# A change to a kernel

A Trainium2 kernel in raw Bass. Each change is traced through the code before it is run; then its result is given, and at the end why.

## The inputs

From the reference program:

~~~python
D_MODEL = 1024
BATCH = 1
SEQ = 1024
DEPTH = 1
DEC_BATCH = 8
DEC_SEQ = 1
PAST_LEN = 2048
PAGE_SIZE = 128
MLA_HEADS = 8
MLA_Q_RANK = 256
MLA_KV_RANK = 128
MLA_NOPE_DIM = 64
MLA_ROPE_DIM = 32
MLA_V_DIM = 64
MLA_LATENT = MLA_KV_RANK + MLA_ROPE_DIM
DIL_PATTERNS = ((128, 1), (512, 4), (2048, 16))
DIL_GROUP_HEADS = 4
DIL_HEADS = DIL_GROUP_HEADS * len(DIL_PATTERNS)
DIL_HEAD_DIM = 64
D_FF = 2816
ROPE_THETA = 10000.0
RMS_EPS = 1e-6
Q_BLOCK = 128
N_BRANCHES = 2
IN_SPLITS = (MLA_Q_RANK, MLA_KV_RANK, MLA_ROPE_DIM,
             DIL_HEADS * DIL_HEAD_DIM, DIL_HEADS * DIL_HEAD_DIM, DIL_HEADS * DIL_HEAD_DIM,
             N_BRANCHES * D_MODEL)
IN_COLS = sum(IN_SPLITS)
kernel_name = "mla_dilated_gated_macaron_step"
~~~

The reference program's inputs, by name, type and shape:

~~~text
x_prompt: float32 [1, 1024, 1024]
x_sample: float32 [8, 1, 1024]
cache_mla: float32 [1, 160, 128, 160]
cache_win0: float32 [1, 8, 128, 2, 4, 64]
cache_win1: float32 [1, 8, 512, 2, 4, 64]
cache_win2: float32 [1, 8, 2048, 2, 4, 64]
page_table: int32 [8, 16]
norm_ffn1: float32 [1, 1024]
ffn1_w_gate: float32 [1, 1024, 2816]
ffn1_w_up: float32 [1, 1024, 2816]
ffn1_w_down: float32 [1, 2816, 1024]
norm_mix: float32 [1, 1024]
w_in: float32 [1, 1024, 4768]
b_gate: float32 [1, 2048]
mla_q_norm: float32 [1, 256]
mla_kv_norm: float32 [1, 128]
mla_w_uq: float32 [1, 256, 768]
mla_w_uk: float32 [1, 128, 8, 64]
mla_w_uv: float32 [1, 128, 8, 64]
w_o_mla: float32 [1, 512, 1024]
w_o_dil: float32 [1, 256, 1024]
w_out: float32 [1, 1024, 1024]
norm_ffn2: float32 [1, 1024]
ffn2_w_gate: float32 [1, 1024, 2816]
ffn2_w_up: float32 [1, 1024, 2816]
ffn2_w_down: float32 [1, 2816, 1024]
norm_final: float32 [1024]
~~~

## The kernel

This version passes the check below. Parts that the changes do not touch are left out, as marked.

~~~python
from contextlib import ExitStack
import numpy as np
import concourse.bass as bass
from concourse import mybir
F32 = mybir.dt.float32
F32R = mybir.dt.float32r
BF16 = mybir.dt.bfloat16
U16 = mybir.dt.uint16
I32 = mybir.dt.int32
ALU = mybir.AluOpType
ACT = mybir.ActivationFunctionType
AX = mybir.AxisListType.X
P = 128
# ... lines 14 to 17 left out
TOK = SEQ + NS
# ... lines 19 to 29 left out
HD = 64
STRIDE = [1, 4, 8]
SLOT_HEAD = [0, 2, 1, 3]
MH = 8
# ... lines 34 to 36 left out
DSCALE = float(HD ** -0.5)
# ... lines 38 to 67 left out
def build(nc, io):
    with ExitStack() as ctx:
# ... lines 70 to 87 left out
        st_rden = sb("st_rden", [P, 8])
# ... lines 89 to 142 left out
        probs = [at(61568, "probs0", [P, 1024]), at(74304, "probs1", [P, 1024])]
        om_hi = at(82560, "om_hi", [P, 4, TOK], F32R)
        om_lo = at(99072, "om_lo", [P, 4, TOK], F32R)
# ... lines 146 to 153 left out
        wukT = at(74496, "wukT", [64, MH * P])
        wuv = at(78592, "wuv", [P, MH * 64])
# ... lines 156 to 169 left out
        u_d = at(73984, "u_d", [NS * GH, 3, NG * HD])
        n_d = at(76288, "n_d", [NS * GH, 16])
        qk_n = at(76352, "qk_n", [NS * GH, NG * HD])
# ... lines 173 to 194 left out
        ps = ctx.enter_context(nc.psum_tensor("ps", [P, 8, 512], F32))
# ... lines 196 to 254 left out
        pT_ready = sem("pT_ready")
        pT_even = sem("pT_even")
        pT_odd = sem("pT_odd")
        pv_ready = sem("pv_ready")
        rden_done = sem("rden_done")
        p_scaled = sem("p_scaled")
        om_hi_done = sem("om_hi_done")
        om_done = sem("om_done")
        dec_landed = sem("dec_landed")
# ... lines 264 to 342 left out
        def prev_tile(g, n):
            return (g == 0 and n > 0) or (g == 1 and n % 2 == 1)
        def n_act_read(c, t):
            if c < 2:
                return 2 * t + c + 1
            return 3 * (c if c < 3 else c - 1) + t + 1
        def n_dve_read(c, t):
            return 3 * (c - 4) + t + 1
        N_VST = [4 + 2 * NG, 4]
        def n_rope_add(e):
            return 4 * (e // 3) + e % 3 + 1 + (e % 3 == 2)
        STEPS = [(h, n) for n in range(8) for h in range(2)]
        PT_GROUPS = []
        for s, (h, n) in enumerate(STEPS):
            for a in range(0, n + 1, 4):
                PT_GROUPS.append((s, a, min(4, n + 1 - a)))
        GROUP_OF = [[g for g, gr in enumerate(PT_GROUPS) if gr[0] == s] for s in range(16)]
        assert len(PT_GROUPS) == 24
        N_MLA = 64
        OM_MLA, OM_ALL = 16, 18
        def pj_act_count(j):
            return 9 * (j // 10) + min(j % 10 + 1, 9)
        def pj_dve_count(j):
            return 9 * (j // 10) + (8 if j % 10 == 8 else min(j % 10 + 1, 9))
        def pT_done(k):
            last = GROUP_OF[4 * (k % 4) + 3][-1] + 1
            return 12 * (k // 4) + (last + 1) // 2, 12 * (k // 4) + last // 2
        def filler(S):
            i, s = divmod(S, 16)
            j = None
# ... lines 373 to 382 stand in the diff
            _, k, kbs = filler(S)
            return k if k is not None and kbs[-1] == 2 * (k % 4) + 1 else None
        def latent_slot(b):
            return (b + NS // 2) % NS
        GSTEPS = [(g, n) for g in range(NG) for n in range(8)]
        V_SLOT = [U_V % RING, (U_V + 1) % RING, (U_V + 2) % RING, (U_V + 3) % RING]
        def by_sequence(z):
            return z.rearrange("p (b x) -> p b x", x=136)[:, :, 0:MH].rearrange("p b h -> p h b")
        DD_N, DD_T, DD_X, DD_P, DD_LAST = 8, 9, 10, 11, 12
        DD_PARTS = {DD_LAST: range(0, 3), DD_LAST + 2: range(3, 6), DD_LAST + 4: range(6, NS)}
        DD_S = [ps[0:32, 6, 256:384], ps[0:32, 6, 384:512], ps[0:32, 7, 256:384]]
        win_in = [io["cache_win0"], io["cache_win1"], io["cache_win2"]]
        win_out = [io["win0_out"], io["win1_out"], io["win2_out"]]
        block = ctx.enter_context(nc.Block())
        @block.sync
        def _(sp):
            def load_unit(n, s):
                sp.dma_start(raw[:, s], io["wstream"][bass.ds(n, 1)].rearrange("a p c -> p (a c)")
# ... lines 401 to 405 left out
            def load_x(t, chunks=slice(0, KD), landed=None):
                sp.dma_start(x[:, chunks, tile(t)], io["xT"].rearrange("m p t -> p m t")[:, chunks, tile(t)]
# ... lines 408 to 410 left out
            sp.dma_start(ones[:], io["ones"]).then_inc(norm_const_landed, 16)
            sp.dma_start(gains[:], io["gains"]).then_inc(norm_const_landed, 16)
# ... lines 413 to 416 left out
            for dst, src in ((ident, "ident"), (identb.bitcast(U16), "identb"), (masks.bitcast(U16), "masks"),
                             (rope_m, "rope_m"), (rope_c, "rope_c"), (rope_s, "rope_s"), (seq_mask, "seq_mask"),
                             (pages, "pages")):
                sp.dma_start(dst[:], io[src]).then_inc(const_landed, 16)
# ... lines 421 to 423 left out
            for part in ((0, N2A), (N2A, N2)):
# ... lines 425 to 429 left out
                if part[0] == 0:
                    sp.wait_ge(down_evac, 2 + 24 * NPAIR)
                    sp.dma_start(io["x_mid"], x[:].rearrange("p m t -> p (m t)")).then_inc(x_kept, 16)
# ... lines 433 to 437 left out
            sp.wait_ge(rope_add, 4 * 12)
            sp.wait_ge(v_ready, 9)
            sp.dma_start(pw_raw[:], io["pairw"][0]).then_inc(pw_landed, 16)
            sp.wait_ge(proj_ready, 96)
            for p in range(4):
                if p < 3:
                    sp.wait_ge(pw_split, p + 1)
                    sp.dma_start(pw_raw[:], io["pairw"][p + 1]).then_inc(pw_landed, 16)
                if p == 2:
                    sp.wait_ge(pj_ready, 40)
                with sp.Fori(0, NPG) as j:
                    for k in range(2):
                        page = sp.value_load(pages[0:1, bass.ds(2 * j + (2 * NPG * p + k), 1)], min_val=0,
                                             max_val=io["cache_mla"].shape[1] - 1)
                        sp.dma_start(latn[:, bass.ds(2 * j + (NPG * latent_slot(2 * p) + k), 1), :],
# ... lines 453 to 460 stand in the diff
                s = STRIDE[g]
                sp.dma_start(v_g[g % 2][:].rearrange("p (r b) c -> p r b c", r=s),
                             io["v_nat"][:, g * 256:(g + 1) * 256].rearrange("(b p r) c -> p r b c", p=P, r=s)
                             ).then_inc(g_landed[g % 2], 16)
            for s in range(3):
                sp.wait_ge(stored[s], 16 * 4)
            for s in range(2):
                sp.wait_ge(v_stored[s], 16 * N_VST[s])
            load_group(0)
            sp.wait_ge(snat_stored, 16 * 10)
            sp.wait_ge(latn_read, NS)
            for b in range(NS):
                sp.dma_start(q_b[:, b], io["q_nat"][b:b + 1].to_broadcast([P, NG * 256])).then_inc(kvd_landed[b], 16)
                for g, (w, d) in enumerate(GROUPS):
                    sp.dma_start(kv_d[:, g, b], win_in[g][b].rearrange("(i d) k h e -> d i (k h e)", d=d)[0]
                                 ).then_inc(kvd_landed[b], 16)
                if b == 1:
                    sp.wait_ge(om_done, OM_ALL)
                    for k, name in enumerate(("q_rows", "k_rows", "v_rows")):
                        sp.dma_start(u_d[:, k], io[name]).then_inc(qd_landed, 16)
                    load_group(1)
            def load_records(g):
                for k in range(NREC):
                    sp.wait_ge(rec_stored[k], 16 * (3 if g == 2 else 2))
                sp.dma_start(recs[:, g], io["rec"][g].rearrange("(n p) c -> p n c", p=P)).then_inc(recs_landed, 16)
            for s, (g, n) in enumerate(GSTEPS):
# ... lines 487 to 493 left out
                sp.dma_start(io["rec"][g][group_tile(g, n)], rec[:, s % NREC]).then_inc(rec_stored[s % NREC], 16)
# ... lines 495 to 497 left out
                if s == DD_LAST + 8:
                    for m in range(EARLY):
                        sp.dma_start(gate_a[m][:], io["gates"][m]).then_inc(ga_landed, 16)
# ... lines 501 to 509 left out
            for m in range(KD):
                for t in range(NT):
# ... lines 512 to 514 left out
                    sp.dma_start(sgt[:, j % 2, :, 0:TILES[t][1]],
                                 io["gates"].rearrange("(a m) p t -> m p a t", a=2)[m][:, :, tile(t)]
# ... lines 517 to 523 left out
                sp.dma_start(x[:, m], io["x_mid"][:, m * TOK:(m + 1) * TOK]).then_inc(x_back, 16)
# ... lines 525 to 540 left out
            for t in range(NT):
                sp.wait_ge(xn_done, 3 * 24 + KD * (t + 1))
                sp.dma_start(io["yT"].rearrange("m p t -> p m t")[:, :, tile(t)], x[:, :, tile(t)]
# ... lines 544 to 548 left out
        def _(pool):
# ... lines 550 to 614 left out
            for b in range(NS):
# ... lines 616 to 618 left out
                nc.gpsimd.tensor_tensor(qk_d[:, b % 2], kv_d[:, :, b, 0:256],
                                        q_b[:, b].rearrange("p (g c) -> p g c", g=NG), ALU.mult).then_inc(dd_pool, 1)
# ... lines 621 to 626 left out
        def _(pe):
            mm = nc.tensor.matmul
            def mm3(out, wh, wl, xh, xl, start, stop):
                a = mm(out, wh, xh, start=start, stop=False)
                mm(out, wh, xl, start=False, stop=False)
                return a, mm(out, wl, xh, start=False, stop=stop)
            def norm(q, t):
# ... lines 634 to 636 left out
                mm(ps[:, t, 0:TILES[t][1]], ones[:], acc[:, tile(t)], start=True, stop=True).then_inc(ss_ready, 1)
# ... lines 638 to 721 left out
            def mm3_tokens(out, k, cols, wh, wl, start, stop):
                a = mm(out, u_hi[:, k, cols], wh, start=start, stop=False)
                mm(out, u_lo[:, k, cols], wh, start=False, stop=False)
                return a, mm(out, u_hi[:, k, cols], wl, start=False, stop=stop)
            for i in range(9):
                cols = slice(i * P, i * P + P) if i < 8 else slice(TOK - P, TOK)
                out01, out2 = ps[:, 6 + i % 2, :], ps[:, 4 + i % 2, 0:256]
                def both(k0, k1):
                    for k in range(k0, k1):
# ... lines 731 to 733 left out
                        a, b = mm3_tokens(out01, k, cols, w_hi[:, V_SLOT[k // 2], part], w_lo[:, V_SLOT[k // 2], part],
# ... lines 735 to 737 left out
                def third():
                    if i == 0:
                        pe.wait_ge(split_done, U_V + 5)
                    for k in range(KD):
                        part = slice((k % 4) * 256, (k % 4) * 256 + 256)
                        a, b = mm3_tokens(out2, k, cols, wv_hi[:, k // 4, part], wv_lo[:, k // 4, part],
# ... lines 744 to 751 left out
                if i == 0:
# ... lines 753 to 755 left out
                    for k in range(6, KD):
                        part = slice((k % 2) * 512, (k % 2) * 512 + 512)
                        _, last = mm3_tokens(out01, k, cols, w_hi[:, V_SLOT[3], part], w_lo[:, V_SLOT[3], part],
# ... lines 759 to 763 left out
                if i == 3:
                    pe.wait_ge(small_sq, 3)
                    for t in range(NT):
                        mm(ps[:, t, 0:TILES[t][1]], ones[:], stage[:, 0, tile(t)], start=True, stop=False)
                        mm(ps[:, t, 0:TILES[t][1]], ones[:], stage[:, 1, tile(t)], start=False, stop=True
                           ).then_inc(small_ss, 1)
                if i in (3, 5):
                    for t in range(1) if i == 3 else range(1, NT):
                        if t > 0:
                            pe.wait_ge(small_std, t)
                        mm(ps[:, (3, 0, 1)[t], 0:TILES[t][1]], ones[:], stage[:, 2, tile(t)], start=True, stop=True
# ... lines 775 to 792 left out
            def projection(j, bank):
# ... lines 794 to 800 left out
                elif e < 8:
                    h, t = divmod(e - 2, NT)
                    for k in range(2):
                        cols = slice((2 * h + k) * P, (2 * h + k + 1) * P)
                        _, last = mm3(ps[:, bank, 0:TILES[t][1]], pw_hi[:, cols], pw_lo[:, cols],
                                      cq_hi[:, k, tile(t)], cq_lo[:, k, tile(t)], k == 0, k == 1)
                else:
                    for n in range(4):
                        out = ps[:, bank, n * P:(n + 1) * P]
                        cols = slice((4 * (e - 8) + n) * P, (4 * (e - 8) + n + 1) * P)
                        mm(out, ckv_hi[:, cols], pw_hi[:, 640:768], start=True, stop=False)
                        mm(out, ckv_lo[:, cols], pw_hi[:, 640:768], start=False, stop=False)
                        last = mm(out, ckv_hi[:, cols], pw_lo[:, 640:768], start=False, stop=True)
                last.then_inc(pj_ready, 1)
            def scores(S):
                i, s = divmod(S, 16)
                h, n = STEPS[s]
# ... lines 818 to 823 left out
                for a in range(0, n + 1, 4):
# ... lines 825 to 827 left out
                    last = mm(ps[:, bank, 0:w], qT[i % 2][h][:, n * P:(n + 1) * P], kT[i % 2][h][:, a * P:a * P + w],
                              start=True, stop=not diag)
                    if diag:
                        last = mm(ps[:, bank, w - P:w], identb[:], masks[:, P:2 * P], start=False, stop=True)
                last.then_inc(scores_ready, 1)
            def transposes(S):
                i, s = divmod(S, 16)
                pe.wait_ge(p_scaled, S + 1)
                for gr in GROUP_OF[s]:
                    _, a, w = PT_GROUPS[gr]
                    if 24 * i + gr >= 2:
                        pe.wait_ge(pT_odd if gr % 2 else pT_even, 12 * i + gr // 2)
                    for k in range(w):
                        last = nc.tensor.transpose(ps[:, 4 + gr % 2, k * P:(k + 1) * P],
                                                   probs[S % 2][:, (a + k) * P:(a + k + 1) * P], ident[:])
                    last.then_inc(pT_ready, 1)
            def values(k, kbs):
                i, g = divmod(k, 4)
                if kbs[0] == 0:
                    even, odd = pT_done(k)
                    pe.wait_ge(pT_even, even)
                    pe.wait_ge(pT_odd, odd)
                    pe.wait_ge(pj_act, pj_act_count(10 * i + 9))
                    pe.wait_ge(pj_dve, pj_dve_count(10 * i + 9))
                    if k >= 2:
                        pe.wait_ge(om_done, k - 1)
                for kb in kbs:
                    c0 = P if kb == 2 * g + 1 else 0
                    for h in range(2):
                        last = mm(ps[h * HD:(h + 1) * HD, 6, (k % 2) * 256 + c0:(k % 2) * 256 + 256],
                                  v_pair[i % 2][:, kb, h * HD:(h + 1) * HD], probsT[k % 2][:, h, kb, c0:256],
                                  start=kb == 0, stop=kb == 2 * g + 1, skip_group_check=True)
                if kbs[-1] == 2 * g + 1:
                    last.then_inc(pv_ready, 1)
            for j in range(10):
                if 2 <= j < 8:
                    pe.wait_ge(act_read, A0 + 42 + (j - 2) + 1)
                if j == 8:
                    pe.wait_ge(pj_act, pj_act_count(1))
                    pe.wait_ge(pj_dve, pj_dve_count(1))
                projection(j, 6 + j if j < 2 else j - 2)
            scores(0)
            for S in range(N_MLA):
                if S < N_MLA - 1:
                    scores(S + 1)
                j, k, kbs = filler(S)
                if j is not None:
                    pe.wait_ge(pj_act, pj_act_count(j - 1))
                    pe.wait_ge(pj_dve, pj_dve_count(j - 1))
# ... lines 877 to 883 stand in the diff
                b, k = divmod(u, 4)
                if k == 0 and b % 2 == 0:
                    pe.wait_ge(latn_landed[b // 2], 16 * 2 * NPG)
                if k == 0:
                    pe.wait_ge(kr_packed, b + 1)
                if u >= 2:
                    pe.wait_ge(lt_lo_done, 2 * (u - 1))
                for j in range(4):
                    page = 4 * k + j
                    nc.tensor.transpose(ps[:, 4 + u % 2, j * P:(j + 1) * P], latn[:, latent_slot(b) * NPG + page, 0:P], ident[:])
                    last = nc.tensor.transpose(ps[0:96, 6 + u % 2, j * P:(j + 1) * P], kr_nat[:, b % 2, page], ident[:])
                last.then_inc(lt_ready, 1)
            pe.wait_ge(om_done, OM_MLA)
            latents_T(0)
            latents_T(1)
            pe.wait_ge(dec_landed, 32)
            pe.wait_ge(qs_kept, 10)
            for h in range(MH):
                last = mm(ps[:, 0, h * NS:(h + 1) * NS], wukT[:, h * P:(h + 1) * P], qs_all[0:64, h],
# ... lines 903 to 906 left out
            for u in range(4 * NS):
# ... lines 908 to 913 left out
                mm(out, z_hi[:, z], lt_hi[:, u % 4], start=b == 0, stop=False)
                mm(out, z_lo[:, z], lt_hi[:, u % 4], start=False, stop=False)
                mm(out, z_hi[:, z], lt_lo[:, u % 4], start=False, stop=False)
                mm(out, z_rope[:, z], krm[:, u % 4], start=False, stop=b == NS - 1).then_inc(lat_read, 1)
            mm(ps[0:64, 4, 0:NS], qabs[:].rearrange("p b h -> p (b h)"), ckv_s[:], start=True, stop=False)
            dm.by(mm(ps[0:64, 4, 0:NS], q_rope[:].rearrange("p b h -> p (b h)"), kr_s[:], start=False, stop=True))
# ... lines 920 to 928 left out
            for b in range(NS):
                out = ps[0:MH, b // 4, (b % 4) * P:(b % 4 + 1) * P]
                heads = slice(b * MH, (b + 1) * MH)
                mm(out, s_newT[:, heads], ckv_nat[:], start=True, stop=False)
                for j in range(NPG):
                    last = mm(out, dprobsT[:, j, heads], latn[:, latent_slot(b) * NPG + j, 0:P], start=False, stop=j == NPG - 1)
# ... lines 935 to 941 left out
            for h in range(MH):
                last = mm(ps[(h % 2) * 64:(h % 2) * 64 + 64, 3 + h % 2, (h // 2) * NS:(h // 2 + 1) * NS],
                          wuv[:, h * 64:(h + 1) * 64], olat[:, :, h], start=True, stop=True)
            dm.by(last)
            dd = Tally(dd_pe)
            def dsampled(s):
# ... lines 948 to 958 left out
                if s in DD_PARTS:
# ... lines 960 to 962 left out
                    for h in range(2):
                        for g in range(NG):
                            mm(ps[64 * h:64 * h + 64, 7, 384 + first:384 + end], u_d[:, 2, g * HD:(g + 1) * HD],
                               diag_d[:, g, first:end], start=g == 0, stop=False, skip_group_check=True)
                    for b in DD_PARTS[s]:
                        for c in range(2):
                            r = b * GH + 2 * c
                            for g in range(NG):
                                last = mm(ps[:, 7, 384 + r:386 + r], kv_d[:, g, b, 256 + c * P:256 + (c + 1) * P],
# ... lines 972 to 974 left out
            def gscores(s):
# ... lines 976 to 984 left out
                for j in (0, 2, 1, 3):
# ... lines 986 to 988 left out
                    mm(out, q_g[g % 2][rows, h // 2, n * P:(n + 1) * P], k_g[g % 2][rows, h // 2, k0:k0 + w],
                       start=j % 2 == 0, stop=False, skip_group_check=True)
                for half in range(2):
                    out = ps[:, 2 * (s % 2) + half, :].rearrange("p (j c) -> p j c", j=2)[:, :, 0:w]
                    last = mm(out, identb[:], mask.unsqueeze(1).to_broadcast([P, 2, w]), start=False, stop=True,
# ... lines 994 to 1008 left out
            def gvalues(s):
# ... lines 1010 to 1017 left out
                for j in range(GH):
                    h = SLOT_HEAD[j]
                    for k in range(2 if two else 1):
                        kt = n - 1 + k if two else n
                        last = mm(ps[:, 6 + s % 2, j * HD:(j + 1) * HD],
                                  gprobsT[:, s % 2, 256 * j + k * P:256 * j + k * P + P],
                                  v_g[g % 2][:, kt, h * HD:(h + 1) * HD], start=k == 0, stop=k == (1 if two else 0))
                last.then_inc(go_ready, 1)
            pe.wait_ge(om_done, OM_ALL)
# ... lines 1027 to 1035 left out
            def merge_mla(bank, m, t, release):
                s = (U_MIX + m) % RING
                for k in range(4):
                    a, b = mm3(ps[:, bank, 0:TILES[t][1]], w_hi[:, s, k * P:(k + 1) * P],
                               w_lo[:, s, k * P:(k + 1) * P], om_hi[:, k, tile(t)], om_lo[:, k, tile(t)],
# ... lines 1041 to 1105 left out
        def _(act):
# ... lines 1107 to 1114 left out
            def root(q, t):
# ... lines 1116 to 1118 left out
                A(rstd[:, tile(t)], ps[:, t, 0:TILES[t][1]], ACT.Sqrt, bias=eps[:], scale=1.0 / D
                  ).then_inc(std_done, 1)
            def upper(q, t, m):
                if q < 3:
                    e = KD * t + m
                    act.wait_ge(xn_done, 24 * q + e + 1)
                    A(u_hi[:, m, tile(t)], xn[:, e % 3, 0:TILES[t][1]], ACT.Copy).then_inc(u_hi_done, 1)
# ... lines 1126 to 1167 left out
            def hidden(f, c, par, p):
                for t in range(NT):
# ... lines 1170 to 1178 left out
                    A(h_hi[:, par, c, tile(t)], h32[:, b, 0:w], ACT.Copy).then_inc(h_hi_done, 1)
# ... lines 1180 to 1190 left out
            def store_roped(c):
                g, w = divmod(c - 4, 4)
                act.wait_ge(rope_add, 4 * (c - 4) + 4)
                dst = io["q_T"] if w < 2 else io["k_T"]
                act.dma_start(dst[g, w % 2], stage[:, (c - 4) % 3, 0:SEQ]).then_inc(stored[(c - 4) % 3], 16)
            for t in range(NT):
                for c in range(2):
                    act.wait_ge(proj_ready, 2 * t + c + 1)
                    A(cq[:, c, tile(t)], ps[:, 3 * c + t, 0:TILES[t][1]], ACT.Copy).then_inc(act_read, 1)
            for c in range(2, N_CHUNK):
                if c == 3:
                    continue
                for t in range(NT):
# ... lines 1204 to 1206 left out
                    if c == 2:
                        A(ckv[:, tile(t)], ps[:, bank, 0:w], ACT.Copy).then_inc(act_read, 1)
                    else:
# ... lines 1210 to 1214 left out
                        for q in range(4):
                            a, b = 32 * q, 32 * (q ^ 1)
                            last = A(swapped[a:a + 32, e % 2, 0:w], ps[b:b + 32, bank, 0:w], ACT.Copy)
# ... lines 1218 to 1221 left out
            def store_v(i):
                act.wait_ge(v_evac, i + 1)
                if i < 8:
                    act.dma_start(io["v_nat"][i * P:(i + 1) * P], v_stage[:, i % 2]).then_inc(v_stored[i % 2], 16)
                    return
                for g in range(NG):
                    src = v_stage[120:128, i % 2, g * 256:(g + 1) * 256]
                    act.dma_start(io["v_rows"].rearrange("(b h) (g e) -> b g h e", h=GH, g=NG)[:, g],
# ... lines 1230 to 1240 left out
            for k in range(2):
                for t in range(NT):
# ... lines 1243 to 1247 left out
                    A(dst, ps[:, bank, 0:TILES[t][1]], ACT.Sqrt, bias=eps[:], scale=1.0 / (256 if k == 0 else P)
# ... lines 1249 to 1252 left out
            act.dma_start(io["ckv_T"], ckv[:]).then_inc(lat_stored, 16)
            act.dma_start(io["kr_T"], kr[64:96, :]).then_inc(lat_stored, 16)
            act.wait_ge(snat_evac, 3)
            nat = samp_nat[:].rearrange("b (g w) p -> b g (w p)", g=NG)
            act.dma_start(io["q_nat"].rearrange("b (g c) -> b g c", g=NG), nat[:, :, 0:256]).then_inc(snat_stored, 16)
            for g in range(NG):
                act.dma_start(win_out[g][:, GROUPS[g][0] - 1, 0].rearrange("b h e -> b (h e)"), nat[:, g, 256:512]
                              ).then_inc(snat_stored, 16)
                for name, c in (("q_rows", 0), ("k_rows", 256)):
                    act.dma_start(io[name].rearrange("(b h) (g e) -> b g h e", h=GH, g=NG)[:, g],
                                  nat[:, g, c:c + 256].rearrange("b (h e) -> b h e", h=GH)).then_inc(snat_stored, 16)
            act.wait_ge(x_kept, 16)
            for k in range(2):
                A(cq_hi[:, k], cq[:, k], ACT.Copy).then_inc(c_hi_done, 1)
            A(ckv_hi[:], ckv[:], ACT.Copy).then_inc(c_hi_done, 1)
            act.wait_ge(c_ready, 2)
            def rope_rows(par, h, r):
                A(kT[par][h][r:r + 32], kr[64:96, 0:SEQ], ACT.Copy).then_inc(kT_rope, 1)
# ... lines 1271 to 1273 left out
            A(ckv_s[:], ckv[:, SEQ:TOK], ACT.Copy).then_inc(kT_rope, 1)
            A(kr_s[:], kr[64:96, SEQ:TOK], ACT.Copy).then_inc(kT_rope, 1)
            P0 = 3 * N_CHUNK
            A0 = n_act_read(15, 2)
            for i in range(4):
                for k in range(4):
                    slot = 1 + k % 2
                    act.wait_ge(stored[slot], 32 * i + (64 + 16 * (k // 2)))
                    A(bias_col[:, k % 2:k % 2 + 1], gains[:, G_BIAS + 4 * i + k:G_BIAS + 4 * i + k + 1], ACT.Copy
# ... lines 1283 to 1290 left out
                    act.dma_start(io["gates"][4 * i + k],
                                  stage[:, slot]).then_inc(stored[slot], 16)
            def projected(j):
# ... lines 1294 to 1296 left out
                bank = (7 if i > 0 else 6 + e if e < 2 else 6 if e == 8 else e - 2)
                act.wait_ge(pj_ready, j + 1)
                if e < 2:
                    A(kT[i % 2][0][0:64, 512 * e:512 * e + 512], ps[0:64, bank, :], ACT.Copy).then_inc(pj_act, 1)
                elif e < 8:
                    h, t = divmod(e - 2, NT)
                    A(qT[i % 2][h][0:64, tile(t)], ps[0:64, bank, 0:TILES[t][1]], ACT.Copy).then_inc(pj_act, 1)
                else:
                    A(v_pair[i % 2][:, 0:4], ps[:, bank, :].rearrange("p (n e) -> p n e", n=4), ACT.Copy
                      ).then_inc(pj_act, 1)
            def exponential(S):
                h, n = STEPS[S % 16]
                w = (n + 1) * P
                act.wait_ge(negmax_done, S + 1)
                if S >= 2:
                    act.wait_ge(pT_ready, 24 * ((S - 2) // 16) + GROUP_OF[(S - 2) % 16][-1] + 1)
# ... lines 1313 to 1318 stand in the diff
                k = 4 * i + n // 2
                for gr in GROUP_OF[s]:
                    if gr % 2:
                        _, a, w = PT_GROUPS[gr]
                        act.wait_ge(pT_ready, 24 * i + gr + 1)
                        if k >= 2:
                            act.wait_ge(pv_ready, k - 1)
                        A(probsT[k % 2][:, h, a:a + w, (n % 2) * P:(n % 2) * P + P],
                          ps[:, 5, 0:w * P].rearrange("p (k c) -> p k c", k=w), ACT.Copy).then_inc(pT_odd, 1)
            def keep_om(k):
                i, g = divmod(k, 4)
                if k == 0:
                    act.wait_ge(stored[1], 64 + 16 * 8)
                    act.wait_ge(stored[2], 64 + 16 * 8)
                    act.wait_ge(snat_stored, 160)
                    for s in range(2):
                        act.wait_ge(v_stored[s], 16 * N_VST[s])
                act.wait_ge(pv_ready, k + 1)
                A(om_hi[:, i, g * 256:(g + 1) * 256], ps[:, 6, (k % 2) * 256:(k % 2) * 256 + 256], ACT.Copy
                  ).then_inc(om_hi_done, 1)
            for j in range(9):
                projected(j)
# ... lines 1341 to 1350 stand in the diff
                if pv_ends(S) is not None:
# ... lines 1352 to 1358 stand in the diff
            A(z_rope[:], zero[0:96].to_broadcast([96, NS * 136]), ACT.Copy).then_inc(q_zeroed, 1)
            act.wait_ge(qs_kept, 10)
            act.wait_ge(q_zeroed, 3)
            for k in range(3):
                da.by(A(by_sequence(z_rope[32 * k:32 * k + 32]), qs_all[64:96], ACT.Copy))
            da.by(A(q_rope[:].rearrange("p b h -> p h b"), qs_all[64:96], ACT.Copy))
            for u in range(4 * NS):
                act.wait_ge(lt_ready, u + 1)
                if u >= 4:
                    act.wait_ge(lat_read, u - 3)
                A(lt_hi[:, u % 4], ps[:, 4 + u % 2, :], ACT.Copy).then_inc(lt_hi_done, 1)
                A(krm[:, u % 4], ps[0:96, 6 + u % 2, :], ACT.Copy).then_inc(lt_hi_done, 1)
            act.wait_ge(dm_v, 9)
            da.by(A(dprobs[:], ps[0:64, 0:4, :].rearrange("p a c -> p (a c)"), ACT.Exp,
                    bias=s_stat[:, 3:4], scale=MSCALE, accum_out=s_stat[:, 4:5]))
            da.by(A(s_stat[:, 5:6], s_stat[:, 0:1], ACT.Exp, bias=s_stat[:, 3:4], scale=MSCALE))
            act.wait_ge(dm_pe, 3)
            for k in range(2):
                da.by(A(dprobsT[:, 8 * k:8 * k + 8], ps[:, 5 + k, :], ACT.Copy))
            act.wait_ge(dm_pe, 6)
            da.by(A(om_hi[0:64, :, SEQ:TOK], ps[0:64, 3, 0:32].rearrange("p (k b) -> p k b", k=4), ACT.Copy))
            da.by(A(om_hi[64:128, :, SEQ:TOK], ps[64:128, 4, 0:32].rearrange("p (k b) -> p k b", k=4), ACT.Copy))
            dda = Tally(dd_act)
            def dsampled(s):
                if s == DD_X:
                    act.wait_ge(dd_v, N_DDX)
                    for g in range(NG):
                        dda.by(A(p_d[:, g], DD_S[g], ACT.Exp, bias=n_d[:, 5:6], scale=DSCALE,
                                 accum_out=n_d[:, 6 + g:7 + g]))
                    dda.by(A(n_d[:, 10:13], n_d[:, 0:3], ACT.Exp, bias=n_d[:, 5:6], scale=DSCALE,
                             accum_out=n_d[:, 9:10]))
            def gcopy_odd(s):
# ... lines 1391 to 1393 left out
                A(gprobsT[:, s % 2, 512:1024].rearrange("p (j c) -> p j c", j=2)[:, :, 0:w],
                  ps[:, 5, :].rearrange("p (j c) -> p j c", j=2)[:, :, 0:w], ACT.Copy).then_inc(gT_odd, 1)
            act.wait_ge(om_done, OM_ALL)
            for s in range(24):
# ... lines 1398 to 1401 left out
                for j in range(GH):
                    last = A(gprobs[:, s % 2, 256 * j:256 * j + w],
                             ps[:, 2 * (s % 2) + j // 2, 256 * (j % 2):256 * (j % 2) + w], ACT.Exp,
                             bias=rec[:, s % NREC, 256 + j:257 + j], scale=DSCALE,
# ... lines 1406 to 1412 left out
            for k in range(4):
                half, c = divmod(k, 2)
                act.wait_ge(oa_ready, k + 1)
                A(od_hi[:, c, half * 512:half * 512 + 512], ps[:, 2 * c + half, :], ACT.Copy).then_inc(od_hi_done, 1)
            A(od_hi[:, :, SEQ:TOK], osd[:], ACT.Copy).then_inc(od_hi_done, 1)
            for j in range(NT * KD):
                m, t = divmod(j, NT)
                act.wait_ge(merged, j + 1)
                A(m_hi[:, m, tile(t)], m32[:, j % 3, 0:TILES[t][1]], ACT.Copy).then_inc(m_hi_done, 1)
# ... lines 1422 to 1425 left out
        def _(dve):
# ... lines 1427 to 1430 left out
            def normalize(q, t, m):
# ... lines 1432 to 1439 left out
                V.scalar_tensor_tensor(dst, x[:, m, tile(t)], gains[:, G_NORM[q] + m:G_NORM[q] + m + 1],
                                       rstd[:, tile(t)], ALU.mult, ALU.mult).then_inc(xn_done, 1)
# ... lines 1442 to 1468 left out
            def hidden(f, c, par, between=None):
                for t in range(NT):
# ... lines 1471 to 1476 left out
                    V.tensor_tensor(h32[:, b, 0:w], ps[:, 3 + t, 0:w], silu[:, b, 0:w], ALU.mult).then_inc(h_mul, 1)
# ... lines 1478 to 1482 left out
            def add_down_block(p, j, m, t):
                dve.wait_ge(down_ready, 24 * p + (j + 2))
                V.scalar_tensor_tensor(x[:, m, tile(t)], ps[:, 6 + j % 2, 0:TILES[t][1]], 0.5, x[:, m, tile(t)],
                                       ALU.mult, ALU.add).then_inc(down_evac, 1)
# ... lines 1487 to 1504 left out
            for c in range(3, N_CHUNK):
                for t in range(NT):
# ... lines 1507 to 1509 left out
                    if c == 3:
# ... lines 1511 to 1513 left out
                        kt.by(V.tensor_tensor(rot[r, t % 2, 0:w], ps[0:32, bank, 0:w], rope_m[0:32, tile(t)], ALU.mult))
                        n = kt.by(V.tensor_tensor(swapped[r, t % 2, 0:w], ps[32:64, bank, 0:w], rope_m[32:64, tile(t)],
                                                  ALU.mult))
# ... lines 1517 to 1525 left out
                    V.tensor_tensor(rot[:, e % 2, 0:w], ps[:, bank, 0:w], rope_c[:, tile(t)], ALU.mult
                                    ).then_inc(dve_read, 1)
                    V.tensor_tensor(swapped[:, e % 2, 0:w], swapped[:, e % 2, 0:w], rope_s[:, tile(t)], ALU.mult
# ... lines 1529 to 1552 left out
            for k in range(2):
                r = rq[:] if k == 0 else stage[:, 0]
                for t in range(NT):
# ... lines 1556 to 1558 left out
                    for c in range(2 if k == 0 else 1):
                        z = cq[:, c, tile(t)] if k == 0 else ckv[:, tile(t)]
                        col = (G_Q if k == 0 else G_KV) + c
                        st.by(V.scalar_tensor_tensor(z, z, gains[:, col:col + 1], r[:, tile(t)], ALU.mult, ALU.mult))
# ... lines 1563 to 1574 left out
            def projected(j):
# ... lines 1576 to 1582 left out
                elif e < 8:
                    h, t = divmod(e - 2, NT)
                    V.tensor_tensor(qT[i % 2][h][64:128, tile(t)], ps[64:128, bank, 0:TILES[t][1]],
                                    rope_m[64:128, tile(t)], ALU.mult).then_inc(pj_dve, 1)
                    if t == NT - 1:
                        dve.wait_ge(pj_act, pj_act_count(j))
                        dve.wait_ge(pj_dve, pj_dve_count(j))
                        V.tensor_copy(qs_all[:, 2 * i + h], qT[i % 2][h][:, SEQ:TOK]).then_inc(qs_kept, 1)
                else:
                    V.tensor_copy(v_pair[i % 2][:, 4:8], ps[:, bank, :].rearrange("p (n e) -> p n e", n=4)
                                  ).then_inc(pj_dve, 1)
            def row_max(S):
                h, n = STEPS[S % 16]
                w = (n + 1) * P
                dve.wait_ge(scores_ready, S + 1)
                V.tensor_reduce(st_max[:, S % 8:S % 8 + 1],
                                ps[:, 2 * (S % 2):2 * (S % 2) + 2, :].rearrange("p a c -> p (a c)")[:, 0:w],
                                axis=AX, op=ALU.max).then_inc(max_done, 1)
# ... lines 1601 to 1614 stand in the diff
                k = 4 * i + n // 2
                for gr in GROUP_OF[s]:
                    if gr % 2 == 0:
                        _, a, w = PT_GROUPS[gr]
                        dve.wait_ge(pT_ready, 24 * i + gr + 1)
                        if k >= 2:
                            dve.wait_ge(pv_ready, k - 1)
                        V.tensor_copy(probsT[k % 2][:, h, a:a + w, (n % 2) * P:(n % 2) * P + P],
                                      ps[:, 4, 0:w * P].rearrange("p (k c) -> p k c", k=w)).then_inc(pT_even, 1)
            def om_lower(k):
                i, g = divmod(k, 4)
                cols = slice(g * 256, (g + 1) * 256)
                dve.wait_ge(om_hi_done, k + 1)
                V.tensor_tensor(om_lo[:, i, cols], ps[:, 6, (k % 2) * 256:(k % 2) * 256 + 256],
                                om_hi[:, i, cols].bitcast(F32), ALU.subtract).then_inc(om_done, 1)
            for j in range(10):
                projected(j)
# ... lines 1632 to 1647 stand in the diff
            for z in (z_hi, z_lo):
                V.tensor_tensor(z[:], zero[:].to_broadcast([P, NS * 136]), zero[:].to_broadcast([P, NS * 136]),
                                ALU.add).then_inc(q_zeroed, 1)
            V.tensor_copy(samp[64:96, 0:MH], qs_all[96:128]).then_inc(qs_kept, 1)
            dve.wait_ge(qs_kept, 9)
            V.tensor_tensor(qs_all[64:96], qs_all[64:96], samp[64:96, 0:MH], ALU.add).then_inc(qs_kept, 1)
            dve.wait_ge(dm_pe, 1)
            dve.wait_ge(q_zeroed, 3)
            q = ps[:, 0, 0:64].rearrange("p (h b) -> p h b", h=MH)
            n = dv.by(V.tensor_copy(by_sequence(z_hi[:]), q))
            dv.by(V.tensor_copy(qabs[:].rearrange("p b h -> p h b"), q))
            dve.wait_ge(dm_v, n)
            dv.by(V.tensor_tensor(by_sequence(z_lo[:]), q, by_sequence(z_hi[:]).bitcast(F32), ALU.subtract))
            dve.wait_ge(dm_act, 3)
            zr = by_sequence(z_rope[64:96])
            dv.by(V.tensor_tensor(zr, qs_all[64:96], zr.bitcast(F32), ALU.subtract))
# ... lines 1664 to 1672 left out
            dv.by(V.tensor_tensor(s_tmp[:], ps[0:64, 4, 0:NS], seq_mask[:], ALU.mult))
# ... lines 1674 to 1681 left out
            dv.by(V.tensor_scalar(s_stat[:, 3:4], s_stat[:, 2:3], -MSCALE, None, ALU.mult))
# ... lines 1683 to 1687 left out
            dv.by(V.tensor_scalar(s_new[:], seq_mask[:], s_stat[:, 5:6], s_stat[:, 7:8], ALU.mult, ALU.mult))
            dv.by(V.tensor_scalar(dprobs[:], dprobs[:], s_stat[:, 7:8], None, ALU.mult))
# ... lines 1690 to 1696 left out
            for k in range(2):
                dve.wait_ge(dm_act, 9 + k)
                r = slice(64 * k, 64 * k + 64)
                V.tensor_tensor(om_lo[r, :, SEQ:TOK], ps[r, 3 + k, 0:32].rearrange("p (k b) -> p k b", k=4),
                                om_hi[r, :, SEQ:TOK].bitcast(F32), ALU.subtract).then_inc(om_done, 1)
            d = Tally(dd_v)
            def dsampled(s):
# ... lines 1704 to 1707 left out
                if s == DD_N:
                    dve.wait_ge(qd_landed, 16 * 3)
                    n = d.by(V.tensor_tensor(qk_n[:], u_d[:, 0], u_d[:, 1], ALU.mult))
# ... lines 1711 to 1714 left out
                if s == DD_X - 1:
# ... lines 1716 to 1721 left out
                    n = d.by(V.tensor_scalar(n_d[:, 5:6], n_d[:, 13:14], -DSCALE, None, ALU.mult))
                    assert n == N_DDX, n
                if s == DD_P - 1:
# ... lines 1725 to 1729 left out
                    n = d.by(V.tensor_scalar(n_d[:, 0:3], n_d[:, 10:13], n_d[:, 15:16], None, ALU.mult))
                    dve.wait_ge(dd_v, n)
                    for g in range(NG):
                        d.by(V.tensor_scalar(diag_d[:, g], ident[0:32, 0:32], n_d[:, g:g + 1], None, ALU.mult))
                    n = d.by(V.tensor_scalar(p_d[:], p_d[:], n_d[:, 15:16], None, ALU.mult))
# ... lines 1735 to 1746 left out
            def gmax(s):
# ... lines 1748 to 1756 left out
                V.tensor_scalar(rec[:, s % NREC, 256:260], st_max[:, 4 * (s % 2):4 * (s % 2) + 4], -DSCALE, None, ALU.mult
# ... lines 1758 to 1776 left out
            def early(j):
# ... lines 1778 to 1782 left out
                V.tensor_tensor(m_part[:, m, tile(t)], ps[:, 4 + j % 4, 0:w], gate_a[m][:, tile(t)], ALU.mult
# ... lines 1784 to 1797 left out
            for g in range(NG):
                n = c.by(V.tensor_tensor(recs[:, g, :, 260:264], recs[:, g, :, 260:264], wgt[:, g], ALU.mult))
# ... lines 1800 to 1806 left out
            for g in range(NG):
                n = c.by(V.tensor_tensor(wgt[:, g], wgt[:, g], dsum[:, 0], ALU.mult))
# ... lines 1809 to 1811 left out
            for half in range(2):
                part = slice(4 * half, 4 * half + 4)
                for g in range(NG):
                    n = c.by(V.tensor_tensor(comb[:, min(g, 1), part].rearrange("p n (j e) -> p n j e", j=GH),
                                             recs[:, g, part, 0:256].rearrange("p n (j e) -> p n j e", j=GH),
                                             wgt[:, g, part].unsqueeze(3).to_broadcast([P, 4, GH, HD]), ALU.mult))
# ... lines 1818 to 1824 left out
            for k in range(4):
                half, c = divmod(k, 2)
                dve.wait_ge(od_hi_done, k + 1)
                cols = slice(half * 512, half * 512 + 512)
                V.tensor_tensor(od_lo[:, c, cols], ps[:, 2 * c + half, :], od_hi[:, c, cols].bitcast(F32), ALU.subtract
# ... lines 1830 to 1838 left out
            for j in range(NT * KD):
# ... lines 1840 to 1848 left out
                if m >= EARLY:
                    V.tensor_tensor(m32[:, j % 3, 0:w], ps[:, bank, 0:w], sgt[:, j % 2, 0, 0:w], ALU.mult
                                    ).then_inc(g_mulA, 1)
                V.tensor_tensor(gated[:, 0:w], ps[:, bank + 1, 0:w], sgt[:, j % 2, 1, 0:w], ALU.mult
# ... lines 1853 to 1875 left out
def weight_stream(w):
    def down_cols(a, cols):
        k = a.shape[0] // P
        return a[:, cols].reshape(k, P, -1).transpose(1, 0, 2).reshape(P, -1)
# ... lines 1880 to 1903 left out
    for g in range(NG):
        for c0 in (c_q, c_k):
            for c in range(2):
                units.append(down_cols(w_in, slice(c0 + g * 256 + c * P, c0 + g * 256 + c * P + P)))
# ... lines 1908 to 1912 left out
    w_dil = w["w_o_dil"][0].reshape(GH, HD, D)[SLOT_HEAD].reshape(GH * HD, D)
    for m in range(KD):
        cols = slice(m * P, m * P + P)
        units.append(np.concatenate([down_cols(w["w_o_mla"][0], cols), down_cols(w_dil, cols),
# ... lines 1917 to 1932 left out
def tables():
# ... lines 1934 to 1939 left out
    c, s = angles(HD)
# ... lines 1941 to 1953 left out
SCRATCH = {
    "q_T": (NG, 2, P, SEQ), "gates": (16, P, TOK), "x_mid": (P, KD * TOK), "rec": (NG, SEQ, 264), "q_nat": (NS, NG * 256),
    "q_rows": (NS * GH, NG * HD), "k_rows": (NS * GH, NG * HD), "v_rows": (NS * GH, NG * HD),
}
OUTPUTS = {
    "yT": (KD, P, TOK), "k_T": (NG, 2, P, SEQ), "v_nat": (SEQ, NG * 256), "ckv_T": (P, TOK), "kr_T": (32, TOK),
    "win0_out": (NS, 128, 2, GH, HD), "win1_out": (NS, 512, 2, GH, HD), "win2_out": (NS, 2048, 2, GH, HD),
}
def kernel(**inputs):
# ... lines 1963 to 1966 left out
    def cols(v):
        return v.reshape(-1, P).T
    arrays = {
# ... lines 1970 to 1972 left out
        "gains": np.concatenate([cols(w[k]) for k in ("norm_ffn1", "norm_mix", "norm_ffn2", "norm_final",
                                                      "mla_q_norm", "mla_kv_norm", "b_gate")], axis=1),
        "wukT": w["mla_w_uk"][0].transpose(2, 1, 0).reshape(64, MH * P),
        "wuv": w["mla_w_uv"][0].reshape(P, MH * 64),
# ... lines 1977 to 1983 left out
    io = {}
    for name, a in arrays.items():
        io[name] = nc.dram_tensor(f"in_{name}", a.shape, mybir.dt.from_np(a.dtype), kind="ExternalInput").ap()
    for name, shape in SCRATCH.items():
        io[name] = nc.dram_tensor(f"scratch_{name}", shape, F32, kind="Internal").ap()
    for name, shape in OUTPUTS.items():
        io[name] = nc.dram_tensor(f"out_{name}", shape, F32, kind="ExternalOutput").ap()
    build(nc, io)
# ... lines 1992 to 1996 left out
    for g, (win, _) in enumerate(GROUPS):
# ... lines 1998 to 2001 left out
        kv = np.stack([k[SEQ - keep:].reshape(keep, GH, HD), v[SEQ - keep:].reshape(keep, GH, HD)], axis=1)
# ... lines 2003 to 2006 left out
~~~

## The check

Each version is built for the chip and then run in the instruction-level simulator with its race detector on. The run must end, and the outputs must be finite and agree with the reference within bounds. A version can fail by a data race, a semaphore race, a deadlock, NaN or inf, wrong values, a read of memory that it has not written, or a refusal by the build. The simulator fills memory that was never written with NaN and refuses most reads of bytes that still belong to an earlier tile. The race detector takes semaphore waits and drains, with what follows from them, as order. Queue order serves between TensorE's matmuls and transposes, except in the row-tile case below; on another engine it does not order a compute instruction's write after an earlier compute instruction's read, whatever the distance. It also counts as data races, when nothing orders them, two engines on one PSUM bank and 32-partition quadrant, reads included; two matmuls from different row tiles of one tiling mode into one bank and quadrant; and two Pool instructions in which different Q7 cores both read or both write the same 16 partitions, the cores being counted from each operand's start partition. A wait on an engine's compute instruction covers its earlier compute instructions. Most reads of SBUF or PSUM bytes last written under another tensor's name are refused, padding included.

## Change 1, to the kernel above

~~~diff
--- before.py
+++ after.py
@@ -373,10 +373,11 @@
             first = 4 if i == 0 else 0
             if i < 3 and first <= s < first + 10:
                 j = 10 * (i + 1) + s - first
-            pv = {5: (4 * i, (0, 1)), 9: (4 * i + 1, (0, 1)), 10: (4 * i + 1, (2, 3)), 13: (4 * i + 2, (0, 1)),
-                  14: (4 * i + 2, (2, 3)), 15: (4 * i + 2, (4, 5))}
+            pv = {6: (4 * i, (0, 1)), 10: (4 * i + 1, (0, 1)), 11: (4 * i + 1, (2, 3)), 14: (4 * i + 2, (0, 1)),
+                  15: (4 * i + 2, (2, 3))}
             if i > 0:
-                pv.update({1: (4 * i - 1, (0, 1, 2)), 2: (4 * i - 1, (3, 4, 5)), 3: (4 * i - 1, (6, 7))})
+                pv.update({0: (4 * i - 2, (4, 5)), 2: (4 * i - 1, (0, 1, 2)), 3: (4 * i - 1, (3, 4, 5)),
+                           4: (4 * i - 1, (6, 7))})
             k, kbs = pv.get(s, (None, ()))
             return j, k, kbs
         def pv_ends(S):
@@ -453,8 +454,6 @@
                                      io["cache_mla"][0, bass.ds(page, 1)].rearrange("a p c -> p a c")
                                      ).then_inc(latn_landed[p], 16)
             sp.wait_ge(om_done, OM_MLA)
-            sp.dma_start(wukT[:], io["wukT"]).then_inc(dec_landed, 16)
-            sp.dma_start(wuv[:], io["wuv"]).then_inc(dec_landed, 16)
             def load_group(g):
                 sp.dma_start(q_g[g % 2][:], io["q_T"][g].rearrange("c p t -> p c t")).then_inc(g_landed[g % 2], 16)
                 sp.dma_start(k_g[g % 2][:], io["k_T"][g].rearrange("c p t -> p c t")).then_inc(g_landed[g % 2], 16)
@@ -877,7 +876,10 @@
                     projection(j, 7)
                 if k is not None:
                     values(k, kbs)
-                transposes(S)
+                if S > 0:
+                    transposes(S - 1)
+            values(14, (4, 5))
+            transposes(N_MLA - 1)
             values(15, range(8))
             dm = Tally(dm_pe)
             def latents_T(u):
@@ -1313,6 +1315,12 @@
                 A(probs[S % 2][:, 0:w], ps[:, 2 * (S % 2):2 * (S % 2) + 2, :].rearrange("p a c -> p (a c)")[:, 0:w],
                   ACT.Exp, bias=st_negm[:, S % 8:S % 8 + 1], scale=MSCALE,
                   accum_out=st_den[:, S % 8:S % 8 + 1]).then_inc(probs_done, 1)
+            def scale(S):
+                h, n = STEPS[S % 16]
+                w = (n + 1) * P
+                act.wait_ge(rden_done, S + 1)
+                A(probs[S % 2][:, 0:w], probs[S % 2][:, 0:w], ACT.Copy, scale=st_rden[:, S % 8:S % 8 + 1]
+                  ).then_inc(p_scaled, 1)
             def copy_odd(S):
                 i, s = divmod(S, 16)
                 h, n = STEPS[s]
@@ -1341,10 +1349,11 @@
             act.wait_ge(lat_stored, 32)
             exponential(0)
             for S in range(N_MLA):
+                if S < N_MLA - 1:
+                    exponential(S + 1)
+                scale(S)
                 if S > 0:
                     copy_odd(S - 1)
-                if S < N_MLA - 1:
-                    exponential(S + 1)
                 j, _, _ = filler(S)
                 if j is not None:
                     projected(j)
@@ -1352,7 +1361,11 @@
                     keep_om(pv_ends(S))
                 if S < 4:
                     rope_rows(1, S // 2, 64 + 32 * (S % 2))
+            keep_om(14)
             copy_odd(N_MLA - 1)
+            act.wait_ge(pT_ready, 24 * 4)
+            act.dma_start(wukT[:], io["wukT"]).then_inc(dec_landed, 16)
+            act.dma_start(wuv[:], io["wuv"]).then_inc(dec_landed, 16)
             keep_om(15)
             da = Tally(dm_act)
             act.wait_ge(om_done, OM_MLA)
@@ -1601,14 +1614,9 @@
                 dve.wait_ge(max_done, S + 1)
                 V.tensor_scalar(st_negm[:, S % 8:S % 8 + 1], st_max[:, S % 8:S % 8 + 1], -MSCALE, None, ALU.mult
                                 ).then_inc(negmax_done, 1)
-            def scale(S):
-                h, n = STEPS[S % 16]
-                w = (n + 1) * P
+            def reciprocal_sum(S):
                 dve.wait_ge(probs_done, S + 1)
                 V.reciprocal(st_rden[:, S % 8:S % 8 + 1], st_den[:, S % 8:S % 8 + 1]).then_inc(rden_done, 1)
-                dve.wait_ge(rden_done, S + 1)
-                V.tensor_scalar(probs[S % 2][:, 0:w], probs[S % 2][:, 0:w], st_rden[:, S % 8:S % 8 + 1], None, ALU.mult
-                                ).then_inc(p_scaled, 1)
             def copy_even(S):
                 i, s = divmod(S, 16)
                 h, n = STEPS[s]
@@ -1632,16 +1640,17 @@
                 if j == 7:
                     row_max(0)
             for S in range(N_MLA):
+                if S < N_MLA - 1:
+                    row_max(S + 1)
+                reciprocal_sum(S)
                 if S > 0:
                     copy_even(S - 1)
-                scale(S)
-                if S < N_MLA - 1:
-                    row_max(S + 1)
                 j, _, _ = filler(S)
                 if j is not None:
                     projected(j)
                 if pv_ends(S) is not None:
                     om_lower(pv_ends(S))
+            om_lower(14)
             copy_even(N_MLA - 1)
             om_lower(15)
             dv = Tally(dm_v)
~~~

### Trace

1. Hunks in order.
- `filler`: each `values` slot moves one step later: k=4i at s=6; 4i+1 at 10, 11; 4i+2 at 14, 15 and, for kbs (4,5), at s=0 of the next i; 4i-1 at s=2, 3, 4.
- SP: the `wukT`/`wuv` loads (`dec_landed`) are removed.
- PE: `transposes(S-1)` replaces `transposes(S)`; tail `values(14,(4,5))`, `transposes(63)`, `values(15)`.
- ACT: new `scale(S)`, in place on `probs[S%2]`, reads `st_rden`, increments `p_scaled`. Order: exp(S+1), scale(S), copy_odd(S-1), projected, keep_om. Tail: `keep_om(14)`, wait on `pT_ready` 96, the two loads.
- DVE: `scale` shrinks to `reciprocal_sum`. Order: row_max(S+1), reciprocal_sum(S), copy_even(S-1). Tail: `om_lower(14)`.

2. Groups. For s<8, n≤3, there is one group per step, gr=s. For s=8..15 there are two: (8,9), (10,11), ... (22,23). Even groups use bank 4 and DVE; odd groups use bank 5 and ACT.

3. Queues per trip S.
- PE: scores(S+1), projection, values, transposes(S-1).
- ACT: exp(S+1), scale(S), copy_odd(S-1).
- DVE: row_max(S+1), recip(S), copy_even(S-1).

4. Does the loop form a cycle? `exponential(S+1)` has `act.wait_ge(pT_ready, 24 * ((S - 2) // 16) + GROUP_OF[(S - 2) % 16][-1] + 1)`, so in ACT trip S it needs transposes(S-1), issued at the end of PE trip S.
- transposes(S-1) needs `p_scaled` ≥ S, which is scale(S-1) in ACT trip S-1, earlier.
- It also needs `pT_odd`/`pT_even` ≥ 12i + gr//2, the copy of group gr-2.
- For s≥8 both groups gr-2 belong to step S-2 (for s=8, gr 8 and 9 need gr 6 and 7). copy_odd(S-2) stands in ACT trip S-1 and copy_even(S-2) in DVE trip S-1.
- For s=8 as the transposed step (step 8, PE trip 9): gr 8 waits `pT_even` 4 = groups 0, 2, 4, 6, copy_even(6), DVE trip 7. gr 9 waits `pT_odd` 4 = group 7, copy_odd(7), ACT trip 8. Both come earlier than trip 9.
- DVE trip S: row_max(S+1) needs scores(S+1), at the head of PE trip S; recip(S) needs exp(S) from ACT trip S-1; copy_even(S-1) needs the end of PE trip S.
No edge here points forward.

5. Waits of `scores(S+1)` (lines 818 to 823) are left out. Banks 2(S%2), 2(S%2)+1 were last read by exp(S-1), in ACT trip S-2. That exp needs transposes(S-3), PE trip S-2, which precedes trip S. A wait on `probs_done` for that step can be met in the new order.

6. `values` in PE trip S stands before transposes(S-1), so it may need only copies up to step S-2.
- k=4i, s=6: `pT_done` covers step 3. Copies of step 3 are in trip 4, needing the end of PE trip 4.
- k=4i+1, s=10: step 7, copied in trip 8.
- k=4i+2, s=14: step 11, copied in trip 12.
- k=4i-1, s=2: step 15 of the previous i, transposed in PE trip s=0, copied in ACT and DVE trip s=0.
All are met before the slot.

7. Copies wait `pv_ready` ≥ k-1 before overwriting `probsT[k%2]`, meaning values(k-2) has ended.
- Step n=4 (s=8, k=4i+2): needs pv 4i, ended at s=6.
- n=6 (s=12, k=4i+3): needs 4i+1, ended at s=11; the copy runs in trip 13.
- n=0 (s=0, k=4i): needs 4i-2, now ended in PE trip s=0. copy_even(step 0) is in DVE trip 1.
- n=2 (s=4, k=4i+1): needs 4i-1, ended in PE trip s=4; the copy is in trip 5.
Each release precedes its copy.

8. `pv_ends` order: s=0 (4i-2), 4 (4i-1), 6 (4i), 11 (4i+1), ascending, so `pv_ready`, `om_hi_done` and `om_done` count k+1. For i=3, k=14 ends in the tail and `keep_om(14)`, `om_lower(14)` are added. The total stays 16 = `OM_MLA`.

9. Bank 6 holds two halves, and the Trainium skill (PSUM — Partial Sum Buffer) states that two engines on one bank and quadrant collide even at disjoint columns. `values(k)` waits only `om_done` ≥ k-1, that is om_lower(k-2). What orders its writes after keep_om(k-1) and om_lower(k-1)?
- k=4i+1 starts at s=10, and om_lower(4i) is in DVE trip 6. `pT_even` for step 6 is copied in trip 7, after it on the same engine, and a wait covers earlier instructions.
- k=4i+2, s=14: om_lower(4i+1) is in DVE trip 11. `pT_done` needs copy_even(11) in DVE trip 12, later. keep_om precedes om_lower through `om_hi_done`.
- k=4i, s=6: om_lower(4i-1) is in DVE trip 4, after copy_even(3). `pT_done(4i)` gives last=4, even = 2, groups 0 and 2, so copy_even(2) in trip 3; odd is copy_odd(3) in ACT trip 4, before keep_om. These do not cover it. PE trip 6 begins with scores(7), whose unseen waits reach exp(5) or row_max(5), both at the head of trip 4, too early. PE trip 5 ran transposes(4): `p_scaled` 5 is scale(4), trip 4, before keep_om. The projection in trip 6 waits `pj_act_count(j-1)`, `pj_dve_count(j-1)`. For i=1, 2, j-1 was handled in ACT and DVE trip 5, after om_lower in trip 4, which closes it. For i=3, `filler` has `if i < 3`, so no projection exists.

10. Follow i=3: values(12,(0,1)) in PE trip 54, against keep_om(11) and om_lower(11) in trip 52.
- Printed PE waits since values(11) ended in trip 52: transposes(51) `p_scaled` 52, `pT_odd` 37; transposes(52) in trip 53 `p_scaled` 53 (scale(52)), `pT_even` 38 (copy_even(50), trip 51).
- values(12): `pT_even` 38, `pT_odd` 38 (copy_odd(51), ACT trip 52, before keep_om(11)), `om_done` 11 (om_lower(10), since om_lower(11) gives 12), `pj_*` for j=39, long past.
- scale(52) follows recip(52), which stands before om_lower(11) in DVE trip 52.
- scores(55) cannot wait on row_max(55) or exp(55). The bank's earlier readers are exp(53) and row_max(53), at the heads of trip 52. Reaching om_lower(11) would need row_max(54) or later, a reader of the other bank pair.
- In the old order keep_om and om_lower(11) were in trip 51, followed on DVE by scale(52), which transposes(52) awaited before values(12) in trip 53. That link is gone.
So the PE write to `ps[:, 6, 0:256]` is unordered with the ACT and DVE reads of `ps[:, 6, 256:512]`, on all quadrants.

11. k=4i-1 at s=2, against om_lower(4i-2) in DVE trip 0. `pT_done` needs copy_even(15) in that same trip, before om_lower. For i=1, 2 the projection waits at s=1 and 2 cover the DVE's projected in trips 0 and 1; trip 1's follows om_lower. Values(11), i=3, PE trip 50, has no projection: transposes(48) waits scale(48) and `pT_even` 36 (copy_even(47)), both before keep_om(10) and om_lower(10) in trip 48. This is the same gap, and it comes first.

12. Remaining places.
- `scale` reads `probs` after exp(S) through `probs_done`, recip and `rden_done`.
- The ACT loads overwrite `probs1` (74304 to 78400 holds `wukT` at 74496) after `pT_ready` 96.
- In the tail, values(15) waits `om_done` 14 and copy_even(63), which follows om_lower(14), so it is ordered.

13. No deadlock appears. The first fault is values(11) at S=50 writing bank 6 with no printed order after keep_om(10) and om_lower(10); values(12) repeats it. The detector works from semaphore order, so a PSUM bank conflict is forecast on any schedule.

Verdict before the run: it fails with a data race (chance of passing: 10 in 100).

### Result

The version failed with a data race.

~~~text
PsumBankConflict: PSUM bank conflict (core 0): PE WRITE(ps) and the earlier Activation READ(ps) both use PSUM bank 6, partitions 0-31, and nothing orders them: the earlier instruction is Activation instruction #709 and engine PE is only synchronized with Activation instructions through #708.
Prior Instruction I-19907 : ACT Activation wait:S[pv_ready]>=11 out=[dt.float32r@om_hi_97_set+2576:[[4128, 128], [1, 256]]] in=[dt.float32@ps_set+3072:[[4096, 128], [1, 256]], 0, 1, 0] func=ActivationFunctionType.Copy  update:S[om_hi_done]++1
Current Instruction I-10642 :  PE Matmult wait:S[om_done]>=10 out=[dt.float32@ps_set+3328:[[4096, 64], [1, 256]]] in=[dt.float32@probsT1_94_set:[[4096, 128], [1, 256]], dt.float32@v_pair0_91_set:[[1024, 128], [1, 64]]] start_tensor_calc=True stop_tensor_calc=False tile_size=(128, 64) tile_position=(0, 0) 
~~~

## Trying a fix

Step 11 found it. The matmul's `om_done>=10` is `values(11)`'s wait, and the Activation with `pv_ready>=11` is `keep_om(10)`, #709; PE is synchronized through #708 only. The wait must cover `om_lower(k-1)`, which follows `keep_om(k-1)`: count k, from k=1. This also closes step 10's `values(12)`.

~~~diff
--- before.py
+++ after.py
@@ -849,6 +849,6 @@
                     pe.wait_ge(pj_act, pj_act_count(10 * i + 9))
                     pe.wait_ge(pj_dve, pj_dve_count(10 * i + 9))
-                    if k >= 2:
-                        pe.wait_ge(om_done, k - 1)
+                    if k >= 1:
+                        pe.wait_ge(om_done, k)
                 for kb in kbs:
                     c0 = P if kb == 2 * g + 1 else 0
~~~

`om_done` at k includes `om_lower(k-1)`, whose `om_hi_done` wait covers `keep_om(k-1)`, so both readers finish before bank 6 is written. In the loop those reads stand in trips before the PE trip of `values(k)`; in the tail `om_lower(14)` needs only `values(14,(4,5))`. No cycle results. The remaining risks are the left-out waits of `scores` and the early loads: `wuv`, from 78592 to 80640, covers bytes whose earlier use is not printed. Chance of passing: 86 in 100.

The patched version passed the check.

The run confirms that the check passes with `pe.wait_ge(om_done, k)`; it was not run on a chip. The patch cures the fault, since both readers of `values(k-1)`'s result now finish before `values(k)` writes. It gives up nothing that was legal: starting one group while the other half of bank 6 is still being read on the same quadrants is the fault itself. The rest of the change stays, and no other place needs the mend.

## Why change 1 failed

The Trainium skill ("PSUM — Partial Sum Buffer") makes two engines on one bank and quadrant need order even at disjoint columns. Before the change k=10 ended at S=47. The copies of step 47, which `pT_done(11)` awaits, stood in trip 48, after `keep_om(10)` and `om_lower(10)`, and so ordered them. With the change k=10 ends at S=48, and on both engines its reads follow those copies.

A chip is exposed as well: if the accesses overlap in time, the skill page gives a `PSUM_COLLISION` error and mostly wrong reads (not run).

The trace in hindsight. Step 11 decided it, building on step 9's bank rule and `if i < 3`.

A false slip, in step 5: "Banks 2(S%2), 2(S%2)+1". `scores(S+1)` and `exponential(S-1)` use banks 2((S+1)%2) and 2((S+1)%2)+1. Step 4's "For s≥8 both groups gr-2 belong to step S-2" fails for s=8, where group 6 belongs to step 6, which is S-3; its next line handles that case correctly. In step 12 only `wukT` overlaps `probs1`: `wuv` starts at 78592, past the end of `probs1` at 78400.

Steps 5, 9 and 10 rested on the left-out waits of `scores`. The message settles this for S=50: PE is synchronized with ACT only through #708. For S=54 (step 10) nothing printed settles it.

The second place, `values(12)` in step 10, was not reported, as the failing run stopped before it. The patched version waits there for `om_done` 12, and the run passed.

To carry over. When a software pipeline is shifted by a step and two accumulators share the halves of one PSUM bank on the same quadrants, find for each matmul group the wait that orders it after the readers of the other half. Check the last outer trip separately, where incidental waits such as those of a filler projection are absent.
